# A change to a kernel

A Trainium2 kernel in Tile. Each change is traced through the code before it is run; then its result is given, and at the end why.

## The inputs

From the reference program:

~~~python
D_MODEL = 1024
BATCH = 1
SEQ = 128
DEPTH = 2
DEC_BATCH = 1
DEC_SEQ = 512
PAST_LEN = 128
GRID_W = 64
CHUNK = 16
N_EVEN = (DEPTH + 1) // 2
N_ODD = DEPTH // 2
EPS = 1e-6
H_A = 4
DK_A = 128
DV_A = 128
H_B = 4
DK_B = 64
DV_B = 128
GLA_RANK = 16
GLA_GATE_NORM = 16.0
H_C = 8
DK_C = 128
DV_C = 128
ROPE_BASE = 10000.0
W_A = H_A * DV_A
W_B = H_B * DV_B
W_EVEN = W_A + W_B
W_ODD = H_C * DV_C
EVEN_SPLITS = [H_A * DK_A, W_A, H_A * DK_A, H_A * DK_A, W_A, H_B * DK_B, H_B * DK_B, W_B, W_B, GLA_RANK, GLA_RANK]
EVEN_SPLIT_IDX = np.cumsum(EVEN_SPLITS)[:-1].tolist()
D_IN_EVEN = int(sum(EVEN_SPLITS))
ODD_SPLIT_IDX = [H_C * DK_C, 2 * H_C * DK_C, 2 * H_C * DK_C + W_ODD]
D_IN_ODD = 2 * H_C * DK_C + 2 * W_ODD
kernel_name = "hybrid_hgrn2_gla_retention_diffusion_step"
_drawn_inputs = setup_inputs
def setup_inputs(seed: int = 0) -> dict:
    key = jax.random.key(seed)
    ks = jax.random.split(key, 24)
    f32 = jnp.float32
    nrm = lambda k, shape, s: jax.random.normal(k, shape, f32) * s
    ret_init = jnp.asarray(np.log(2.0 ** (5.0 + np.arange(H_C)) - 1.0), dtype=f32)
    return {
        "x_prompt": nrm(ks[0], (BATCH, SEQ, D_MODEL), 1.0),
        "x_sample": nrm(ks[1], (DEC_BATCH, DEC_SEQ, D_MODEL), 1.0),
        "state_hgrn": nrm(ks[2], (DEC_BATCH, N_EVEN, 2, H_A, DK_A, DV_A), 0.5),
        "state_gla": nrm(ks[3], (DEC_BATCH, N_EVEN, 2, H_B, DK_B, DV_B), 0.5),
        "state_ret": nrm(ks[4], (DEC_BATCH, N_ODD, 2, H_C, DK_C, DV_C), 1.0),
        "c": nrm(ks[5], (DEC_BATCH, D_MODEL), 1.0),
        "c_ctx": nrm(ks[6], (D_MODEL,), 1.0),
        "norm_w": 1.0 + nrm(ks[7], (DEPTH, D_MODEL), 0.02),
        "ada_w": nrm(ks[8], (DEPTH, D_MODEL, 3 * D_MODEL), 0.5 * D_MODEL ** -0.5),
        "ada_b": nrm(ks[9], (DEPTH, 3 * D_MODEL), 0.02),
        "w_in_even": nrm(ks[10], (N_EVEN, D_MODEL, D_IN_EVEN), D_MODEL ** -0.5),
        "hgrn_lb": nrm(ks[11], (N_EVEN + 1, H_A * DK_A), 0.5),
        "gla_gk_w": nrm(ks[12], (N_EVEN, 2, GLA_RANK, H_B * DK_B), GLA_RANK ** -0.5),
        "gla_gk_b": nrm(ks[13], (N_EVEN, 2, H_B * DK_B), 0.02),
        "gn_even": 1.0 + nrm(ks[14], (N_EVEN, W_EVEN), 0.02),
        "w_out_even": nrm(ks[15], (N_EVEN, W_EVEN, D_MODEL), W_EVEN ** -0.5),
        "w_in_odd": nrm(ks[16], (N_ODD, D_MODEL, D_IN_ODD), D_MODEL ** -0.5),
        "ret_decay": ret_init[None, None, :] + nrm(ks[17], (N_ODD, 2, H_C), 0.1),
        "gn_odd": 1.0 + nrm(ks[18], (N_ODD, W_ODD), 0.02),
        "w_out_odd": nrm(ks[19], (N_ODD, W_ODD, D_MODEL), W_ODD ** -0.5),
        "final_norm_w": 1.0 + nrm(ks[20], (D_MODEL,), 0.02),
    }
def setup_inputs(seed=0):
    import zlib
    import numpy as np
    out = dict(_drawn_inputs(seed))
    spreads = {}
    factors = {'state_hgrn': 8.0,
     'state_gla': 8.0,
     'gla_gk_b': 6.083,
     'gn_even': 8.0,
     'gn_odd': 8.0,
     'final_norm_w': 2.94}
    for name, (base, spread) in spreads.items():
        noise = np.random.default_rng([zlib.crc32(name.encode()), seed]).standard_normal(out[name].shape)
        drawn = base * np.exp(spread * noise) if base else spread * noise
        out[name] = __import__('jax').numpy.asarray(drawn.astype(out[name].dtype))
    for name, factor in factors.items():
        out[name] = (out[name] * factor).astype(out[name].dtype)
    return out
~~~

## The kernel

This version passes the check below.

~~~python
from collections import deque
from contextlib import ExitStack
import concourse.bass as bass
import concourse.tile as tile
from concourse import mybir
from concourse._compat import with_exitstack
F32 = mybir.dt.float32
F32R = mybir.dt.float32r
U8 = mybir.dt.uint8
I32 = mybir.dt.int32
AF = mybir.ActivationFunctionType
ALU = mybir.AluOpType
PSUM = bass.MemoryType.PSUM
D = 1024
T = 640
KC = 8
NT = 5
GROUPS = ((0, 256), (256, 384))
EPS = 1e-6
LEVELS = (1, 2, 4, 8, 16, 32, 64)
TILE_ORDER = (2, 3, 4, 0, 1)
C_AQ, C_AI, C_AFF, C_AFB, C_AG = 0, 512, 1024, 1536, 2048
C_BQ, C_BK, C_BV, C_BG, C_BL = 2560, 2816, 3072, 3584, 4096
O_Q, O_K, O_V, O_G = 0, 1024, 2048, 3072
FWD_TILES, BWD_TILES = (0, 1, 2, 3), (0, 2, 3, 4)
LOOK = 4
def group_of(t):
    return (0, t * 128) if t < 2 else (1, (t - 2) * 128)
def ap(view, off, dims):
    return bass.AP(tensor=view.tensor, offset=view.offset + off, ap=[list(view.ap[0])] + [list(d) for d in dims])
@with_exitstack
def hybrid_kernel(
    ctx: ExitStack,
    tc: tile.TileContext,
    x_prompt, x_sample, state_hgrn, state_gla, state_ret, c, c_ctx, norm_w, ada_w, ada_b,
    w_in_even, hgrn_lb, gla_gk_w, gla_gk_b, gn_even, w_out_even, w_in_odd, ret_decay, gn_odd,
    w_out_odd, final_norm_w, k_first, k_mask, k_rope, k_lag, k_ramp,
    y_prompt, y_sample, new_hgrn, new_gla, new_ret,
):
    nc = tc.nc
    V, S, G, PE, SP = nc.vector, nc.scalar, nc.gpsimd, nc.tensor, nc.sync
    MUL, ADD, SUB = ALU.mult, ALU.add, ALU.subtract
    const = ctx.enter_context(tc.tile_pool(name="const", bufs=1))
    hp = ctx.enter_context(tc.tile_pool(name="hp", bufs=1))
    wp = ctx.enter_context(tc.tile_pool(name="wp", bufs=9))
    tok = ctx.enter_context(tc.tile_pool(name="tok", bufs=12))
    misc = ctx.enter_context(tc.tile_pool(name="misc", bufs=2))
    psp = ctx.enter_context(tc.tile_pool(name="psp", bufs=8, space=PSUM))
    dram = ctx.enter_context(tc.tile_pool(name="dram", bufs=1, space=bass.MemoryType.DRAM))
    ctx.enter_context(tc.manual_schedule(engines={mybir.EngineType.PE}))
    def ps(name="ps"):
        return psp.tile([128, 512], F32, tag="ps", name=name)
    def tokt(name):
        return tok.tile([128, D], F32, tag="tok", name=name)
    def t25(name):
        return misc.tile([128, T], F32, tag="t25", name=name, bufs=3)
    x_rows = [x_prompt[0]] + [x_sample[0, 128 * i:128 * i + 128, :] for i in range(4)]
    y_rows = [y_prompt[0]] + [y_sample[0, 128 * i:128 * i + 128, :] for i in range(4)]
    bg, low_bg, clock, deferred = [], [], [0.0], deque()
    def mm(out, lhsT, rhs, share=1, **kw):
        n = 1
        for _, cnt in rhs.ap[1:]:
            n *= cnt
        clock[0] += (max(n, 256) / 2400.0 if lhsT.dtype == F32R else max(n, 128) / 600.0) / share
        PE.matmul(out, lhsT, rhs, **kw)
    def transpose(out, in_):
        clock[0] += 0.109
        PE.transpose(out, in_, ident[0:in_.shape[0], 0:in_.shape[0]])
    def add_bg(gen, delay=0.0, queue=bg):
        queue.append([gen, clock[0] + delay])
    def step(queue):
        e, late = queue[0], len(deferred) if queue is bg else 0
        try:
            e[1] = clock[0] + (next(e[0]) or 0.0)
        except StopIteration:
            queue.pop(0)
            return
        flush(late)
    def flush(n):
        for _ in range(n):
            deferred.popleft()()
    def run(gen):
        for _ in gen:
            while bg and bg[0][1] <= clock[0]:
                step(bg)
            if low_bg and low_bg[0][1] <= clock[0]:
                step(low_bg)
    def drain(left=0, queue=bg):
        while len(queue) > left:
            if queue is bg and low_bg and queue[0][1] > clock[0]:
                step(low_bg)
            clock[0] = max(clock[0], queue[0][1]) if queue is low_bg or not low_bg else clock[0] + 0.3
            if queue[0][1] <= clock[0]:
                step(queue)
        if not left and queue is bg:
            flush(len(deferred))
    cf = const.tile([128, 130], F32, name="cf")
    x_t = [tokt(f"x{t}") for t in range(NT)]
    SP.dma_start(x_t[0], x_rows[0])
    SP.dma_start(cf, k_first)
    ident, sel = cf[:, 0:128], cf[:, 128:130]
    condr = const.tile([16, 128], F32, name="condr")
    nc.scalar.dma_start(condr[0:8, :], c_ctx.rearrange("(k p) -> k p", p=128))
    nc.scalar.dma_start(condr[8:16, :], c.rearrange("o (k p) -> (o k) p", p=128))
    NV = 76
    O_NW, O_LB, O_GKB, O_AB = (0, 8), 16, 24, (28, 52)
    vrows = const.tile([NV, 128], F32, name="vrows")
    ACTQ = nc.scalar
    ACTQ.dma_start(vrows[0:16, :], norm_w.rearrange("l (k p) -> (l k) p", p=128))
    ACTQ.dma_start(vrows[16:24, :], hgrn_lb.rearrange("l (k p) -> (l k) p", p=128))
    ACTQ.dma_start(vrows[24:28, :], gla_gk_b.rearrange("o d (k p) -> (o d k) p", p=128))
    ACTQ.dma_start(vrows[28:76, :], ada_b.rearrange("l (k p) -> (l k) p", p=128))
    mask = const.tile([128, 7, 128], U8, name="mask")
    mhalf = const.tile([128, 1], F32, name="mhalf")
    V.memset(mhalf, -0.5)
    tiny = const.tile([128, 1], F32, name="tiny")
    V.memset(tiny, 1e-38)
    vecs = const.tile([128, NV], F32, name="vecs")
    condp = const.tile([128, KC, 32], F32, name="condp")
    V.memset(condp, 0.0)
    ab = [const.tile([128, 3, KC, 2], F32, name=f"ab{l}") for l in range(2)]
    def rinv(ssum, n, count):
        v = misc.tile([128, 8], F32, tag="rv", name="rv", bufs=3)
        G.tensor_scalar(v[:, :n], ssum, 1.0 / count, EPS, op0=MUL, op1=ADD)
        r = misc.tile([128, 8], F32, tag="rr", name="rr", bufs=3)
        G.tensor_tensor(r[:, :n], v[:, :n], mhalf.to_broadcast([128, n]), op=ALU.pow)
        return r
    specs, loaded, made = [], {}, [0]
    def spec(src):
        specs.append(src)
        return len(specs) - 1
    def raw_load(src):
        raw = wp.tile([128, 512], F32, tag="raw", name="raw", bufs=4)
        r3 = raw.rearrange("p (a b) -> p a b", a=src.shape[1])
        SP.dma_start(r3, src)
        return raw, r3
    def weights(i, look=None):
        while made[0] <= min(i + (LOOK if look is None else look), len(specs) - 1):
            n = made[0]
            src = specs[n]
            raw, _ = raw_load(src)
            wh = wp.tile([128, 512], F32R, tag="wh", name="wh", bufs=8)
            S.copy(wh, raw)
            wl = wp.tile([128, 512], F32R, tag="wl", name="wl", bufs=8)
            G.tensor_tensor(wl, raw, wh.bitcast(F32), op=SUB)
            loaded[n] = tuple(w.rearrange("p (a b) -> p a b", a=src.shape[1]) for w in (wh, wl))
            made[0] += 1
        return loaded[i]
    def fm_spec(w, c0):
        w3 = w.rearrange("(k p) n -> p k n", p=128)
        return [spec(w3[:, 4 * j:4 * j + 4, c0:c0 + 128]) for j in range(2)]
    def tm_spec(w, c0):
        w3 = w.rearrange("(k p) n -> p k n", p=128)
        return [spec(w3[:, j:j + 1, c0:c0 + 512]) for j in range(KC)]
    def group_split(name, g):
        n = GROUPS[g][1]
        return tuple(hp.tile([128, KC, n], F32R, tag=f"{p}{g}", name=f"{name}{p}{g}") for p in "hl")
    def three(out, wh, wl, hh, hl, first, last, swap=False):
        for n, (a, b) in enumerate(((wh, hh), (wh, hl), (wl, hh))):
            if swap:
                a, b = b, a
            mm(out, a, b, start=first and n == 0, stop=last and n == 2)
    def proj_fm(ids, act, use):
        for g in (1, 0):
            n = GROUPS[g][1]
            p = ps("pf")
            hh, hl = act[g]
            for k in range(KC):
                wh, wl = weights(ids[k // 4])
                three(p[:, :n], wh[:, k % 4, :], wl[:, k % 4, :], hh[:, k, :], hl[:, k, :], k == 0, k == KC - 1)
                if k % 2 and k < 7:
                    yield
            use(g, p)
            yield
    def proj_tm(ids, act, use, order=TILE_ORDER):
        for t in order:
            g, o = group_of(t)
            hh, hl = act[g]
            p = ps("pt")
            for k in range(KC):
                wh, wl = weights(ids[k])
                three(p, wh[:, 0, :], wl[:, 0, :], hh[:, k, o:o + 128], hl[:, k, o:o + 128],
                      k == 0, k == KC - 1, swap=True)
                if k % 2 and k < 7:
                    yield
            use(t, p)
            yield
    def ada_load(l, col, pool, **kw):
        w3 = ada_w[l].rearrange("(k p) n -> p k n", p=128)
        for h in range(2):
            t = pool.tile([128, 4, 128], F32, name="araw", **kw)
            SP.dma_start(t, w3[:, 4 * h:4 * h + 4, col:col + 128])
            yield h, t
    def ada_mm(p, n, h, w):
        for kk in range(4):
            mm(p[32 * kk:32 * kk + 32, 128 * n:128 * n + 128], condp[:, 4 * h + kk, :], w[:, kk, :],
               share=4, start=h == 0, stop=h == 1)
    def ada_finish(l, p, parts, k0, nk=None):
        nk = nk or 4 // len(parts)
        nc_ = nk * len(parts)
        row = misc.tile([128, 512], F32, tag="arow", name="arow", bufs=1)
        S.copy(row[:, 0:128 * nc_], p[:, 0:128 * nc_])
        yield 1.0
        q = ps("padv")
        for n in range(nc_):
            mm(q[:, 2 * n:2 * n + 2], row[:, 128 * n:128 * n + 128], sel, start=True, stop=True)
        qv = q[:, 0:2 * nc_].rearrange("p (s k c) -> p s k c", s=len(parts), k=nk)
        bias = vecs[:, O_AB[l]:O_AB[l] + 24].rearrange("p (s k) -> p s k", s=3)
        for i, part in enumerate(parts):
            dst = ab[l][:, part, k0:k0 + nk, :]
            V.tensor_tensor(dst, qv[:, i], bias[:, part, k0:k0 + nk].unsqueeze(2).to_broadcast([128, nk, 2]), op=ADD)
            if part == 1:
                V.tensor_scalar(dst, dst, 1.0, None, op0=ADD)
                nw = vecs[:, O_NW[l] + k0:O_NW[l] + k0 + nk]
                V.tensor_tensor(dst, dst, nw.unsqueeze(2).to_broadcast([128, nk, 2]), op=MUL)
    def ada_stream(l, groups):
        def halves():
            for parts, k0 in groups:
                nk = 4 // len(parts)
                for n in range(4):
                    col = 1024 * parts[n // nk] + 128 * (k0 + n % nk)
                    for h, w in ada_load(l, col, wp, tag="araw", bufs=3):
                        yield n, h, w
        src = halves()
        queue = deque([next(src), next(src)])
        for parts, k0 in groups:
            p = ps("pada")
            for _ in range(8):
                nxt = next(src, None)
                if nxt:
                    queue.append(nxt)
                yield 2.0
                ada_mm(p, *queue.popleft())
            yield from ada_finish(l, p, parts, k0)
            if parts == (2,) and k0:
                yield 1.0
                gate_out(l)
    gate_tiles, gate_dram = {}, {}
    def gate_out(l):
        p = ps("pgate")
        transpose(p[0:16, 0:128], ab[l][:, 2].rearrange("p k c -> p (k c)"))
        rows16 = misc.tile([16, 128], F32, tag="grow", name="grow", bufs=1)
        V.tensor_copy(rows16, p[0:16, 0:128])
        gate_dram[l] = dram.tile([16, 128], F32, name=f"gate{l}")
        ACTQ.dma_start(gate_dram[l], rows16)
    def gate_rows(l):
        gates = gate_tiles[l] = [tokt(f"gate{l}{cc}") for cc in range(2)]
        g = gate_dram[l]
        for cc in range(2):
            ACTQ.dma_start(gates[cc].rearrange("p (k n) -> p k n", k=KC),
                           bass.AP(tensor=g.tensor, offset=g.offset + 128 * cc, ap=[[0, 128], [256, KC], [1, 128]]))
    gated = set()
    def finish_head(l, o, y, gn, col):
        ss = misc.tile([128, 8], F32, tag="ss", name="ss", bufs=3)
        for j, (p, i, _) in enumerate(o):
            junk = misc.tile([128, 128], F32, tag="junk", name="junk", bufs=1)
            S.activation(junk, p[:, 128 * i:128 * i + 128], AF.Square, accum_out=ss[:, j:j + 1])
        r = rinv(ss[:, :len(o)], len(o), 128)
        def finish():
            for j, (p, i, t) in enumerate(o):
                have = (l, col, t) in gated
                gated.add((l, col, t))
                dst = y[t][:, col:col + 128]
                V.scalar_tensor_tensor(dst, p[:, 128 * i:128 * i + 128], r[:, j:j + 1],
                                       dst if have else gn[:, col:col + 128], op0=MUL, op1=MUL)
        deferred.append(finish)
    def gate_use(l, y, gn, c0):
        def use(t, p):
            sg = misc.tile([128, 512], F32, tag="sg", name="sg")
            S.activation(sg, p, AF.Silu)
            have = [(l, c0 + 128 * n, t) in gated for n in range(4)]
            gated.update((l, c0 + 128 * n, t) for n in range(4))
            for a in range(4):
                if a and have[a] == have[a - 1]:
                    continue
                b = a
                while b < 4 and have[b] == have[a]:
                    b += 1
                dst = y[t][:, c0 + 128 * a:c0 + 128 * b]
                V.tensor_tensor(dst, dst if have[a] else gn[:, c0 + 128 * a:c0 + 128 * b],
                                sg[:, 128 * a:128 * b], op=MUL)
        return use
    def y_transposed(y, act, g):
        off, n = GROUPS[g]
        hh, hl = act[g]
        for k in range(KC):
            p = ps("pyt")
            for i in range(n // 128):
                transpose(p[:, 128 * i:128 * i + 128], y[off // 128 + i][:, 128 * k:128 * k + 128])
            S.copy(hh[:, k, :], p[:, :n])
            V.tensor_tensor(hl[:, k, :], p[:, :n], hh[:, k, :].bitcast(F32), op=SUB)
            yield 0.3
    def rms(x, out):
        ss = misc.tile([128, 8], F32, tag="ss", name="ssx", bufs=3)
        S.activation(out, x, AF.Square, accum_out=ss[:, 0:1])
        return rinv(ss[:, 0:1], 1, D)
    def normed(x, out, junk=None):
        V.tensor_scalar(out, x, rms(x, out if junk is None else junk)[:, 0:1], None, op0=MUL)
    def modulate(l, xn, act, g):
        off, n = GROUPS[g]
        hh, hl = act[g]
        for k in range(KC):
            p = ps("pxt")
            for i in range(n // 128):
                transpose(p[:, 128 * i:128 * i + 128], xn[off // 128 + i][:, 128 * k:128 * k + 128])
            f = t25("hf")
            for a, b, cc in (((0, 128, 0), (128, 256, 1)) if g == 0 else ((0, n, 1),)):
                S.activation(f[:, a:b], p[:, a:b], AF.Identity, scale=ab[l][:, 1, k, cc:cc + 1],
                             bias=ab[l][:, 0, k, cc:cc + 1])
            V.tensor_copy(hh[:, k, :], f[:, :n])
            V.tensor_tensor(hl[:, k, :], f[:, :n], hh[:, k, :].bitcast(F32), op=SUB)
            yield 0.3
    def out_use(l, half, xres, after):
        def use(t, p):
            sl = slice(512 * half, 512 * half + 512)
            tmp = misc.tile([128, 512], F32, tag="sg", name="go")
            V.tensor_tensor(tmp, p, gate_tiles[l][0 if t == 0 else 1][:, sl], op=MUL)
            V.tensor_tensor(xres[t][:, sl], xres[t][:, sl], tmp, op=ADD)
            if half:
                after(t)
        return use
    def states(kv, s, decay, st, out):
        for n in range(3):
            V.scalar_tensor_tensor(s[:, 0, n + 1, :], s[:, 0, n, :], decay(0, n + 1),
                                   kv[0][:, 128 * (n + 1):128 * (n + 2)], op0=MUL, op1=ADD)
            m = 3 - n
            V.scalar_tensor_tensor(s[:, 1, m - 1, :], s[:, 1, m, :], decay(1, m + 1),
                                   kv[1][:, 128 * m:128 * (m + 1)], op0=MUL, op1=ADD)
        for d in range(2):
            S.copy(st[:, d, :], kv[d][:, 0:128])
        ACTQ.dma_start(out, st)
    def kv_products(heads, kt, vcol):
        kv = [ps("pkv") for _ in range(2)]
        for d, tiles in enumerate((FWD_TILES, BWD_TILES)):
            for i, t in enumerate(tiles):
                for (a, b), vc in zip(heads, vcol):
                    mm(kv[d][a:b, 128 * i:128 * i + 128], kt[:, d, i, a:b], v_t[t][:, vc:vc + 128],
                              start=True, stop=True)
        return kv
    def outputs(l, heads, am, vcol, ycol, qd, s, y, gn):
        for g in (1, 0):
            off, n = GROUPS[g]
            os_ = [[(p, i, off // 128 + i) for i in range(n // 128)] for p in [ps("po") for _ in heads]]
            for i in range(n // 128):
                t, cols = off // 128 + i, slice(128 * i, 128 * i + 128)
                for o, A, vc in zip(os_, am, vcol):
                    mm(o[i][0][:, cols], A[:, t, :], v_t[t][:, vc:vc + 128], start=True, stop=t == 0)
                for d in range(2 if t else 0):
                    for o, (a, b) in zip(os_, heads):
                        mm(o[i][0][:, cols], qd(a, b, d, t), s[a:b, d, t - 1, :], share=len(heads),
                           start=False, stop=d == 1)
            for o, yc in zip(os_, ycol):
                finish_head(l, o, y, gn, yc)
            yield 0.5
    w0, w1 = w_in_even[0], w_in_odd[0]
    ids_bv = tm_spec(w0, C_BV)
    ids_b = [(fm_spec(w0, C_BQ + 128 * r), fm_spec(w0, C_BK + 128 * r)) for r in range(2)]
    ids_ai = tm_spec(w0, C_AI)
    ids_h = [[fm_spec(w0, cc + 128 * h) for cc in (C_AQ, C_AFF, C_AFB)] for h in range(4)]
    ids_bg = tm_spec(w0, C_BG)
    ids_ag = tm_spec(w0, C_AG)
    ids_o0 = [tm_spec(w_out_even[0], 512 * half) for half in range(2)]
    ids_v = [tm_spec(w1, O_V + 512 * half) for half in range(2)]
    ids_qk = [(fm_spec(w1, O_Q + 128 * h), fm_spec(w1, O_K + 128 * h)) for h in range(8)]
    ids_g = [tm_spec(w1, O_G + 512 * half) for half in range(2)]
    ids_o1 = [tm_spec(w_out_odd[0], 512 * half) for half in range(2)]
    def ada_first(k):
        chunks = []
        for part in range(2):
            t = tokt("ada").rearrange("p (k n) -> p k n", k=KC)
            col = 1024 * part + 128 * k
            SP.dma_start(t, ada_w[0].rearrange("(k p) n -> p k n", p=128)[:, :, col:col + 128])
            chunks.append(t)
        return chunks
    def ada_first_mm(k, chunks):
        p = ps("pada")
        for n, t in enumerate(chunks):
            for h in range(2):
                ada_mm(p, n, h, t[:, 4 * h:4 * h + 4, :])
        return ada_finish(0, p, (0, 1), k, 1)
    first = ExitStack()
    front = first.enter_context(tc.tile_pool(name="front", bufs=1))
    xnt = [front.tile([128, 4, T], F32, name=f"xnt{half}") for half in range(2)]
    junk = front.tile([128, D], F32, name="junk")
    act = [group_split("h0", g) for g in range(2)]
    def first_h(k, g):
        off, n = GROUPS[g]
        f = xnt[k // 4][:, k % 4, off:off + n]
        for a, b, cc in ((0, 128, 0), (128, 256, 1)) if g == 0 else ((0, n, 1),):
            V.tensor_scalar(f[:, a:b], f[:, a:b], ab[0][:, 1, k, cc:cc + 1], ab[0][:, 0, k, cc:cc + 1],
                            op0=MUL, op1=ADD)
        hh, hl = act[g]
        S.copy(hh[:, k, :], f)
        V.tensor_tensor(hl[:, k, :], f, hh[:, k, :].bitcast(F32), op=SUB)
    def x_square(t):
        return rms(x_t[t], junk)
    def x_scaled(t, r):
        V.tensor_scalar(x_t[t], x_t[t], r[:, 0:1], None, op0=MUL)
    def x_turned(t):
        for half in range(2):
            p = ps("pxt")
            for i in range(4):
                transpose(p[:, 128 * i:128 * i + 128], x_t[t][:, 512 * half + 128 * i:512 * half + 128 * i + 128])
            (S.copy if half else V.tensor_copy)(xnt[half][:, :, 128 * t:128 * t + 128],
                                                p.rearrange("p (k n) -> p k n", k=4))
    SP.dma_start(x_t[1], x_rows[1])
    chunks = {0: ada_first(0)}
    for t in range(2, NT):
        SP.dma_start(x_t[t], x_rows[t])
    weights(ids_bv[0], 0)
    chunks[1] = ada_first(1)
    weights(ids_bv[1], 0)
    chunks[2] = ada_first(2)
    with tc.manual_schedule(engines={mybir.EngineType.Activation, mybir.EngineType.DVE, mybir.EngineType.Pool}):
        p = ps("pv")
        transpose(p[:, 0:16], condr)
        S.activation(condp[:, :, 0:2], p[:, 0:16].rearrange("p (c k) -> p k c", c=2), AF.Silu)
        transpose(p[:, 128:128 + NV], vrows)
        V.tensor_copy(vecs, p[:, 128:128 + NV])
        r = [x_square(t) for t in range(2)]
        fin = ada_first_mm(0, chunks[0])
        next(fin)
        for t in range(NT):
            x_scaled(t, r[t])
            if t == 1:
                for _ in fin:
                    pass
            x_turned(t)
            r += [x_square(i) for i in ((2,), (3, 4), (), (), ())[t]]
        first_h(0, 0)
        first_h(0, 1)
        fin = ada_first_mm(1, chunks[1])
        next(fin)
    pv = [ps(f"pbv{t}") for t in range(NT)]
    for k in range(KC):
        wh, wl = weights(ids_bv[k], 1 if k < 6 else LOOK)
        if k + 3 < KC:
            chunks[k + 3] = ada_first(k + 3)
        for t in range(NT):
            g, o = group_of(t)
            three(pv[t], wh[:, 0, :], wl[:, 0, :], act[g][0][:, k, o:o + 128], act[g][1][:, k, o:o + 128],
                  k == 0, k == KC - 1, swap=True)
            if k + 1 < KC and t == 0:
                for _ in fin:
                    pass
                first_h(k + 1, 0)
                first_h(k + 1, 1)
            if k + 2 < KC and t == 1:
                fin = ada_first_mm(k + 2, chunks[k + 2])
                next(fin)
    first.close()
    rows_e = ExitStack()
    rows = rows_e.enter_context(tc.tile_pool(name="rows_e", bufs=1))
    lbv = const.tile([128, 4], F32, name="lbv")
    clb = const.tile([128, 4], F32, name="clb")
    nclb = const.tile([128, 4], F32, name="nclb")
    V.tensor_tensor(lbv, vecs[:, O_LB:O_LB + 4], vecs[:, O_LB + 4:O_LB + 8], op=SUB)
    S.activation(clb, lbv, AF.Sigmoid, scale=-1.0)
    S.activation(lbv, lbv, AF.Sigmoid)
    V.tensor_scalar(nclb, clb, -1.0, None, op0=MUL)
    v_t = [tokt(f"v{t}") for t in range(NT)]
    for t in range(NT):
        V.tensor_copy(v_t[t][:, 512:1024], pv[t])
    mask32 = tokt("mask32").bitcast(I32)[:, 0:896]
    ACTQ.dma_start(mask32, k_mask)
    V.tensor_copy(mask, mask32.rearrange("p (h t) -> p h t", h=7))
    gkw = tokt("gkw")[:, 0:512].rearrange("p (d n) -> p d n", d=2)
    G.memset(gkw, 0.0)
    for gg in range(4):
        for d in range(2):
            ACTQ.dma_start(gkw[32 * gg + 16 * d:32 * gg + 16 * d + 16, d, :], gla_gk_w[0, d])
    wbl = tokt("wbl")[:, 0:256].rearrange("p (k n) -> p k n", k=KC)
    ACTQ.dma_start(wbl, w0.rearrange("(k p) n -> p k n", p=128)[:, :, C_BL:C_BL + 32])
    add_bg(ada_stream(0, [((2,), 0), ((2,), 4)]), queue=low_bg)
    add_bg(ada_stream(1, [((0, 1), 2 * j) for j in range(4)] + [((2,), 0), ((2,), 4)]), queue=low_bg)
    def log_sigmoid(z, lg, n, name):
        np_ = z.shape[0]
        az, e, u, w2, pl = (misc.tile([np_, 16], F32, tag=f"ls{i}", name="ls" + name, bufs=1)[:, :n] for i in range(5))
        S.activation(az, z, AF.Abs)
        S.activation(e, az, AF.Sigmoid, scale=-1.0)
        S.activation(u, az, AF.Sigmoid)
        V.reciprocal(u, u)
        V.tensor_tensor(e, e, u, op=MUL)
        V.tensor_scalar(u, e, 2.0, None, op0=ADD)
        V.reciprocal(u, u)
        V.tensor_tensor(u, u, e, op=MUL)
        V.tensor_tensor(w2, u, u, op=MUL)
        V.tensor_scalar(pl, w2, 1.0 / 17.0, None, op0=MUL)
        for m in (15, 13, 11, 9, 7, 5, 3):
            V.scalar_tensor_tensor(pl, pl, 1.0 / m, w2, op0=ADD, op1=MUL)
        V.scalar_tensor_tensor(pl, pl, 1.0, u, op0=ADD, op1=MUL)
        V.tensor_scalar(lg, z, 0.0, None, op0=ALU.min)
        V.scalar_tensor_tensor(lg, pl, -2.0, lg, op0=MUL, op1=ADD)
    def exp_neg(x, r):
        S.activation(r, x, AF.Sigmoid, scale=-1.0)
        S.activation(x, x, AF.Sigmoid)
        V.reciprocal(r, r)
        V.tensor_tensor(x, x, r, op=MUL)
    dk = const.tile([128, 32], F32, name="dk")
    pt = dram.tile([8, 128, 257], F32, name="pt")
    def decays():
        lags = tokt("lags")
        zb, z8 = lags[:, 800:816], lags[0:8, 816:818]
        ACTQ.dma_start(zb, ret_decay.rearrange("o d h -> o (d h)").to_broadcast([128, 16]))
        ACTQ.dma_start(z8, ret_decay.rearrange("o d h -> (o h) d"))
        ACTQ.dma_start(lags[:, 0:2], k_ramp)
        ACTQ.dma_start(lags[0:8, 2:773], k_lag)
        lg = misc.tile([128, 16], F32, tag="lg", name="lg", bufs=1)
        log_sigmoid(zb, lg, 16, "b")
        for d in range(2):
            V.tensor_scalar(dk[:, 8 * d:8 * d + 8], lg[:, 8 * d:8 * d + 8], lags[:, d:d + 1], None, op0=MUL)
        V.tensor_scalar(dk[:, 16:32], lg, 128.0, None, op0=MUL)
        rk = misc.tile([128, 32], F32, tag="rk", name="rk", bufs=1)
        exp_neg(dk, rk)
        l8 = misc.tile([8, 2], F32, tag="l8", name="l8", bufs=1)
        log_sigmoid(z8, l8, 2, "r")
        tab, rt = t25("tab")[0:8, 0:257], t25("rt")[0:8, 0:257]
        V.tensor_scalar(tab, lags[0:8, 2:259], l8[:, 0:1], None, op0=MUL)
        V.scalar_tensor_tensor(tab, lags[0:8, 259:516], l8[:, 1:2], tab, op0=MUL, op1=ADD)
        exp_neg(tab, rt)
        V.tensor_tensor(tab, tab, lags[0:8, 516:773], op=ADD)
        ACTQ.dma_start(pt, tab.unsqueeze(1).to_broadcast([8, 128, 257]))
    def prepare(Q, q, g1):
        G.tensor_tensor(Q[:, 0, :], q, g1[:, 0, :], op=MUL)
        G.tensor_tensor(Q[:, 1, :], q, g1[:, 1, :], op=MUL)
    def row(q, g1, K, Q, diag, heads, vcol, ycol, s0, out, y_t, gn):
        kf, qf = (X.rearrange("p a t -> p (a t)") for X in (K, Q))
        s = rows.tile([128, 2, 4, 128], F32, tag="S", name="S")
        for d, n in ((0, 0), (1, 3)):
            ACTQ.dma_start(s[:, d, n, :], s0[d])
        am = [rows.tile([128, NT, 128], F32, tag="A", name="A", bufs=2) for _ in heads]
        g = [g1]
        def scores(kmat, qv):
            xs = [[ps("px") for _ in GROUPS] for _ in heads]
            for t in TILE_ORDER:
                gr, o = group_of(t)
                for (a, b), x in zip(heads, xs):
                    mm(x[gr][:, o:o + 128], kmat[a:b, 128 * t:128 * t + 128], qv(a, b, 128 * t),
                       share=len(heads), start=True, stop=True)
            return [(A[:, off // 128:(off + n) // 128, :], x[gr][:, :n].rearrange("p (t s) -> p t s", s=128))
                    for A, x in zip(am, xs) for gr, (off, n) in reversed(list(enumerate(GROUPS)))]
        def kmix(h):
            km = t25("km")
            S.copy(km.rearrange("p (n b h) -> p n b h", b=2, h=h),
                   ap(kf, 0, ([2 * h, T // (2 * h)], [T + h, 2], [1, h])))
            return km
        def merge(h):
            nb, nn = T // (2 * h), T // h
            th = g[0].rearrange("p d n -> p (d n)")
            keys = ap(kf, 0, ([T + h, 2], [2 * h, nb], [1, h]))
            V.tensor_tensor(keys, keys, ap(th, 1, ([nn - 1, 2], [2, nb], [0, h])), op=MUL)
            queries = ap(qf, h, ([T - h, 2], [2 * h, nb], [1, h]))
            V.tensor_tensor(queries, queries, ap(th, 0, ([nn + 1, 2], [2, nb], [0, h])), op=MUL)
            t2 = rows.tile([128, 2, nb], F32, tag=f"T{2 * h}", name=f"T{2 * h}")
            V.tensor_tensor(t2, ap(th, 0, ([nn, 2], [2, nb])), ap(th, 1, ([nn, 2], [2, nb])), op=MUL)
            g[0] = t2
        km = kmix(1)
        kmat, dscale = diag
        for A, x in scores(kmat, lambda a, b, o: q[a:b, o:o + 128]):
            S.activation(A, x, AF.Copy, scale=dscale)
        for n, h in enumerate(LEVELS):
            xs = scores(km, lambda a, b, o: ap(qf[a:b], T + o, ([2 * h, 64 // h], [h - T, 2], [1, h])))
            merge(h)
            if h < 64:
                km = kmix(2 * h)
            for A, x in xs:
                V.copy_predicated(A, mask[:, n, :].unsqueeze(1).to_broadcast(list(A.shape)), x)
            yield D_LEVEL
        kt = tokt("kt").rearrange("p (d t n) -> p d t n", d=2, t=4)
        for d, tiles in enumerate((FWD_TILES, BWD_TILES)):
            p = ps("pkt")
            for i, t in enumerate(tiles):
                transpose(p[:, 128 * i:128 * i + 128], K[:, d, 128 * t:128 * t + 128])
            S.copy(kt[:, d], p.rearrange("p (t n) -> p t n", t=4))
        yield D_KT
        kv = kv_products(heads, kt, vcol)
        st = rows.tile([128, 2, 128], F32, tag="st", name="st")
        t128 = g[0]
        states(kv, s, lambda d, t: t128[:, d, t:t + 1], st, out)
        yield D_KV
        yield from outputs(0, heads, am, vcol, ycol, lambda a, b, d, t: Q[a:b, d, 128 * t:128 * t + 128], s, y_t, gn)
    def new_KQ():
        return tuple(rows.tile([128, 2, T], F32, tag=n, name=n, bufs=2) for n in "KQ")
    def new_q():
        return rows.tile([128, T], F32, tag="q", name="q", bufs=2)
    def new_g():
        return rows.tile([128, 2, T], F32, tag="T1", name="T1", bufs=2)
    gla = []
    for r in range(2):
        (K, Q), q = new_KQ(), new_q()
        def use_bq(g, p, q=q):
            off, n = GROUPS[g]
            S.activation(q[:, off:off + n], p[:, :n], AF.Copy, scale=0.125)
        def use_bk(g, p, K=K):
            off, n = GROUPS[g]
            V.tensor_copy(K[:, 0, off:off + n], p[:, :n])
            S.copy(K[:, 1, off:off + n], p[:, :n])
        run(proj_fm(ids_b[r][0], act, use_bq))
        run(proj_fm(ids_b[r][1], act, use_bk))
        gla.append((K, Q, q, new_g()))
    low = t25("low")
    for g, (off, n) in enumerate(GROUPS):
        p = ps("plow")
        for k in range(KC):
            gg = k % 4
            for part in range(2):
                mm(p[32 * gg:32 * gg + 32, :n], wbl[:, k, :], act[g][part][:, k, :].bitcast(F32), share=4,
                   start=k < 4 and part == 0, stop=k >= 4 and part == 1)
        S.copy(low[:, off:off + n], p[:, :n])
    def gla_gates(r):
        K, Q, q, g1 = gla[r]
        e = Q
        for d in range(2):
            b = vecs[:, O_GKB + 2 * d + r:O_GKB + 2 * d + r + 1]
            for g, (off, n) in enumerate(GROUPS):
                p = ps("pz")
                mm(p[:, :n], gkw[:, d, 128 * r:128 * r + 128], low[:, off:off + n], start=True, stop=True)
                S.activation(e[:, d, off:off + n], p[:, :n], AF.Abs, bias=b)
                V.tensor_scalar(g1[:, d, off:off + n], p[:, :n], b, 0.0, op0=ADD, op1=ALU.min)
        S.activation(e, e, AF.Exp, scale=-1.0)
        S.activation(e, e, AF.Ln, bias=1.0)
        V.tensor_tensor(g1, g1, e, op=SUB)
        y0 = [t25("y0") for d in range(2)]
        for d in range(2):
            S.activation(y0[d], g1[:, d, :], AF.Exp, scale=1.0 / 16.0)
        for d in range(2):
            S.activation(e[:, d, :], y0[d], AF.Ln, bias=tiny)
        V.scalar_tensor_tensor(e, g1, 1.0 / 16.0, e, op0=MUL, op1=SUB)
        for d in range(2):
            V.scalar_tensor_tensor(g1[:, d, :], e[:, d, :], 1.0, y0[d], op0=ADD, op1=MUL)
        prepare(Q, q, g1)
    gla_gates(0)
    gla_gates(1)
    y_t = [tokt(f"y{t}") for t in range(NT)]
    gn = tokt("gn")
    ACTQ.dma_start(gn, gn_even[0:1, :].to_broadcast([128, D]))
    for r in range(2):
        K, Q, q, g1 = gla[r]
        s0 = [state_gla[0, 0, d, 2 * r:2 * r + 2].rearrange("h k v -> (h k) v") for d in range(2)]
        cols = [512 + 256 * r, 640 + 256 * r]
        add_bg(row(q, g1, K, Q, (K[:, 0, :], 2.0), [(0, 64), (64, 128)], cols, cols, s0,
                   new_gla[0, 0, :, 2 * r:2 * r + 2].rearrange("d h k v -> (h k) d v"), y_t, gn), D_GLA + 8.0 * r)
    def v_use(t, p):
        S.copy(v_t[t][:, 0:512], p)
    run(proj_tm(ids_ai, act, v_use))
    for h in range(4):
        q = new_q()
        def use_aq(g, p, q=q):
            off, n = GROUPS[g]
            S.activation(q[:, off:off + n], p[:, :n], AF.Silu)
        run(proj_fm(ids_h[h][0], act, use_aq))
        drain(1)
        g1 = new_g()
        def use_af(d, g1=g1):
            def use(g, p):
                off, n = GROUPS[g]
                S.activation(g1[:, d, off:off + n], p[:, :n], AF.Sigmoid)
            return use
        run(proj_fm(ids_h[h][1], act, use_af(0)))
        run(proj_fm(ids_h[h][2], act, use_af(1)))
        K, Q = new_KQ()
        V.tensor_scalar(K, g1,
                        nclb[:, h:h + 1], clb[:, h:h + 1], op0=MUL, op1=ADD)
        V.tensor_scalar(g1, g1, clb[:, h:h + 1], lbv[:, h:h + 1], op0=MUL, op1=ADD)
        ks = t25("ks")
        G.tensor_tensor(ks, K[:, 0, :], K[:, 1, :], op=ADD)
        prepare(Q, q, g1)
        add_bg(row(q, g1, K, Q, (ks, 1.0), [(0, 128)], [128 * h], [128 * h], [state_hgrn[0, 0, d, h] for d in range(2)],
                   new_hgrn[0, 0, :, h].rearrange("d k v -> k d v"), y_t, gn), D_PREP)
    run(proj_tm(ids_bg, act, gate_use(0, y_t, gn, 512)))
    run(proj_tm(ids_ag, act, gate_use(0, y_t, gn, 0)))
    drain()
    xres = [tokt(f"xr{t}") for t in range(NT)]
    for t in TILE_ORDER:
        SP.dma_start(xres[t], x_rows[t])
    yact = [None, group_split("y0", 1)]
    for _ in y_transposed(y_t, yact, 1):
        pass
    gate_rows(0)
    rows_e.close()
    decays()
    x1 = dram.tile([NT, 128, D], F32, name="x1")
    xn1 = {}
    def after0(t):
        SP.dma_start(x1[t], xres[t])
        xn1[t] = tokt("xn")
        normed(xres[t], xn1[t])
    def out_and_next(l, ids, y, yact, xres, after, nxt):
        yact[0] = group_split(f"y{l}", 0)
        add_bg(y_transposed(y, yact, 0))
        run(proj_tm(ids[0], yact, out_use(l, 0, xres, after), order=(2, 3, 4)))
        drain()
        run(proj_tm(ids[0], yact, out_use(l, 0, xres, after), order=(0, 1)))
        run(proj_tm(ids[1], yact, out_use(l, 1, xres, after), order=(2, 3, 4, 0)))
        if nxt:
            nxt()
        run(proj_tm(ids[1], yact, out_use(l, 1, xres, after), order=(1,)))
        drain()
    act1 = [None, None]
    def next1():
        act1[1] = group_split("h1", 1)
        add_bg(modulate(1, xn1, act1, 1), 1.0)
    out_and_next(0, ids_o0, y_t, yact, xres, after0, next1)
    drain(queue=low_bg)
    rows = ctx.enter_context(tc.tile_pool(name="rows_o", bufs=1))
    cs = rows.tile([128, 2, 512], F32, name="cs")
    ACTQ.dma_start(cs, k_rope.rearrange("p (c t) -> p c t", c=2))
    cos, sin = cs[:, 0, :], cs[:, 1, :]
    dm3 = rows.tile([128, 8, 128], F32, name="dm3")
    ACTQ.dma_start(dm3, bass.AP(tensor=pt.tensor, offset=pt.offset + 128, ap=[[256, 128], [128 * 257, 8], [1, 128]]))
    qdec = [rows.tile([128, 8, 128], F32, name=f"qdec{d}") for d in range(2)]
    for d, off in enumerate((129, 0)):
        ACTQ.dma_start(qdec[d], bass.AP(tensor=pt.tensor, offset=pt.offset + off, ap=[[0, 128], [128 * 257, 8], [1, 128]]))
    gn1 = tokt("gn1")
    ACTQ.dma_start(gn1, gn_odd[0:1, :].to_broadcast([128, D]))
    v1_t = [tokt(f"v1{t}") for t in range(NT)]
    y1 = [tokt(f"y1{t}") for t in range(NT)]
    v_t[:] = v1_t
    def v1_use(half):
        def use(t, p):
            S.copy(v1_t[t][:, 512 * half:512 * half + 512], p)
        return use
    run(proj_tm(ids_v[0], act1, v1_use(0), order=(2,)))
    act1[0] = group_split("h1", 0)
    add_bg(modulate(1, xn1, act1, 0), 1.0)
    run(proj_tm(ids_v[0], act1, v1_use(0), order=(3, 4)))
    drain()
    run(proj_tm(ids_v[0], act1, v1_use(0), order=(0, 1)))
    run(proj_tm(ids_v[1], act1, v1_use(1)))
    def rope(h, qk):
        rot = rows.tile([128, 2, 512], F32, tag="rot", name="rot", bufs=1)
        for b in range(4):
            ACTQ.dma_start(rot[32 * b:32 * b + 32], qk[32 * (b ^ 1):32 * (b ^ 1) + 32, :, 128:T])
        lat = qk[:, :, 128:T]
        V.tensor_tensor(lat, lat, cos.unsqueeze(1).to_broadcast([128, 2, 512]), op=MUL)
        V.tensor_tensor(rot, rot, sin.unsqueeze(1).to_broadcast([128, 2, 512]), op=MUL)
        V.tensor_tensor(lat, lat, rot, op=ADD)
        qd = rows.tile([128, 2, 4, 128], F32, tag="qd", name="qd", bufs=2)
        for d in range(2):
            V.tensor_tensor(qd[:, d], qk[:, 0, 128:T].rearrange("p (t n) -> p t n", t=4),
                            qdec[d][:, h, :].unsqueeze(1).to_broadcast([128, 4, 128]), op=MUL)
        return qd
    def ret_row(h, qk, qd):
        s = rows.tile([128, 2, 4, 128], F32, tag="S", name="S")
        for d, n in ((0, 0), (1, 3)):
            ACTQ.dma_start(s[:, d, n, :], state_ret[0, 0, d, h])
        A = rows.tile([128, NT, 128], F32, tag="A", name="A", bufs=2)
        kt = tokt("kt").rearrange("p (d t n) -> p d t n", d=2, t=4)
        for g in (1, 0):
            off, n = GROUPS[g]
            p, pk = ps("px"), ps("pkt")
            for i in range(n // 128):
                t = off // 128 + i
                mm(p[:, 128 * i:128 * i + 128], qk[:, 1, 128 * t:128 * t + 128], qk[:, 0, 128 * t:128 * t + 128],
                   start=True, stop=True)
            for i in range(n // 128):
                t = off // 128 + i
                transpose(pk[:, 128 * i:128 * i + 128], qk[:, 1, 128 * t:128 * t + 128])
            V.tensor_tensor(A[:, off // 128:(off + n) // 128, :], p[:, :n].rearrange("p (t s) -> p t s", s=128),
                            dm3[:, h, :].unsqueeze(1).to_broadcast([128, n // 128, 128]), op=MUL)
            p3 = pk[:, :n].rearrange("p (t s) -> p t s", s=128)
            for d, (dst, src) in enumerate((((2, 4), (0, 2)), ((1, 4), (0, 3))) if g else (((0, 2), (0, 2)), ((0, 1), (0, 1)))):
                S.activation(kt[:, d, dst[0]:dst[1], :], p3[:, src[0]:src[1], :], AF.Copy,
                             scale=dk[:, 8 * d + h:8 * d + h + 1])
        yield D_KT
        kv = kv_products([(0, 128)], kt, [128 * h])
        st = rows.tile([128, 2, 128], F32, tag="st", name="st")
        states(kv, s, lambda d, t: dk[:, 16 + 8 * d + h:17 + 8 * d + h], st, new_ret[0, 0, :, h].rearrange("d k v -> k d v"))
        yield D_KV
        yield from outputs(1, [(0, 128)], [A], [128 * h], [128 * h], lambda a, b, d, t: qd[:, d, t - 1, :], s, y1, gn1)
    for h in range(8):
        drain(1)
        qk = rows.tile([128, 2, T], F32, tag="qk", name="qk", bufs=3)
        def use_q1(g, p, qk=qk):
            off, n = GROUPS[g]
            S.copy(qk[:, 0, off:off + n], p[:, :n])
        def use_k1(g, p, qk=qk):
            off, n = GROUPS[g]
            S.activation(qk[:, 1, off:off + n], p[:, :n], AF.Copy, scale=128.0 ** -0.5)
        run(proj_fm(ids_qk[h][0], act1, use_q1))
        run(proj_fm(ids_qk[h][1], act1, use_k1))
        add_bg(ret_row(h, qk, rope(h, qk)), D_ROPE)
    run(proj_tm(ids_g[0], act1, gate_use(1, y1, gn1, 0)))
    run(proj_tm(ids_g[1], act1, gate_use(1, y1, gn1, 512)))
    drain()
    xres1 = [tokt(f"xr1{t}") for t in range(NT)]
    for t in TILE_ORDER:
        SP.dma_start(xres1[t], x1[t])
    yact1 = [None, group_split("y1", 1)]
    for _ in y_transposed(y1, yact1, 1):
        pass
    gate_rows(1)
    fw = tokt("fw")
    ACTQ.dma_start(fw, final_norm_w.unsqueeze(0).to_broadcast([128, D]))
    def after1(t):
        yo = tokt("yo")
        r = rms(xres1[t], yo)
        V.scalar_tensor_tensor(yo, xres1[t], r[:, 0:1], fw, op0=MUL, op1=MUL)
        SP.dma_start(y_rows[t], yo)
    out_and_next(1, ids_o1, y1, yact1, xres1, after1, None)
D_LEVEL, D_KT, D_KV, D_GLA, D_PREP, D_ROPE = 3.2, 2.0, 2.0, 16.0, 6.0, 9.0
_INS = ['x_prompt', 'x_sample', 'state_hgrn', 'state_gla', 'state_ret', 'c', 'c_ctx', 'norm_w', 'ada_w', 'ada_b',
        'w_in_even', 'hgrn_lb', 'gla_gk_w', 'gla_gk_b', 'gn_even', 'w_out_even', 'w_in_odd', 'ret_decay', 'gn_odd',
        'w_out_odd', 'final_norm_w']
_OUTS = [(1, 128, 1024), (1, 512, 1024), (1, 1, 2, 4, 128, 128), (1, 1, 2, 4, 64, 128), (1, 1, 2, 8, 128, 128)]
def _constants():
    import numpy as np
    i = np.arange(128)
    first = np.zeros((128, 130), np.float32)
    first[:, 0:128] = np.eye(128)
    for g in range(4):
        for cc in range(2):
            first[32 * g + cc, 128 + cc] = 1.0
    mask = np.stack([((i[:, None] // (2 * h)) == (i[None, :] // (2 * h))) & ((i[:, None] // h) != (i[None, :] // h))
                     for h in LEVELS], 1).astype(np.int32).reshape(128, 7 * 128)
    t = np.arange(512)
    inv = (np.float32(10000.0) ** (-np.arange(0, 64, 2, dtype=np.float32) / np.float32(64))).astype(np.float32)
    pos = np.where(i[:, None] < 64, t[None, :] // 64, t[None, :] % 64).astype(np.float32)
    ang = (pos * inv[i % 32][:, None]).astype(np.float32).astype(np.float64)
    rope = np.concatenate([np.cos(ang), np.sin(ang) * np.where(i % 64 < 32, -1.0, 1.0)[:, None]], 1).astype(np.float32)
    j = np.arange(-128, 129)
    lag = np.tile(np.concatenate([np.maximum(j, 0), np.maximum(-j, 0), j == 0]).astype(np.float32), (8, 1))
    ramp = np.stack([127 - i, i], 1).astype(np.float32)
    return [("k_first", first), ("k_mask", mask), ("k_rope", rope), ("k_lag", lag), ("k_ramp", ramp)]
def kernel(**inputs):
    import numpy as np
    import concourse.bacc as bacc
    from concourse.bass_utils import run_bass_kernel_spmd
    nc = bacc.Bacc("TRN2", target_bir_lowering=False, num_devices=1)
    arrays, args = {}, []
    for name, a in [(n, inputs[n]) for n in _INS] + _constants():
        a = np.ascontiguousarray(a)
        arrays[f"in_{name}_dram"] = a
        args.append(nc.dram_tensor(f"in_{name}_dram", a.shape, mybir.dt.from_np(a.dtype), kind="ExternalInput").ap())
    for i, shape in enumerate(_OUTS):
        args.append(nc.dram_tensor(f"out_{i}_dram", shape, F32, kind="ExternalOutput").ap())
    with tile.TileContext(nc) as tc:
        hybrid_kernel(tc, *args)
    r = run_bass_kernel_spmd(nc, [arrays], core_ids=[0])
    return tuple(r.results[0][f"out_{i}_dram"] for i in range(len(_OUTS)))
~~~

## The check

Each version is built for the chip and then run in the instruction-level simulator with its race detector on. The run must end, and the outputs must be finite and agree with the reference within bounds. A version can fail by a data race, a semaphore race, a deadlock, NaN or inf, wrong values, a read of memory that it has not written, or a refusal by the build. The simulator fills memory that was never written with NaN and refuses most reads of bytes that still belong to an earlier tile. Tile gives a tile its slot at its first write; tiles of one tag take their slots in the order in which the code first writes them, while other ready work may be reordered; a deadlock over slots is found when the kernel is built.

## Change 1, to the kernel above

~~~diff
--- before.py
+++ after.py
@@ -113,6 +113,8 @@
     mask = const.tile([128, 7, 128], U8, name="mask")
     mhalf = const.tile([128, 1], F32, name="mhalf")
     V.memset(mhalf, -0.5)
+    eps = const.tile([128, 1], F32, name="eps")
+    V.memset(eps, EPS)
     tiny = const.tile([128, 1], F32, name="tiny")
     V.memset(tiny, 1e-38)
     vecs = const.tile([128, NV], F32, name="vecs")
@@ -310,15 +312,11 @@
             V.tensor_copy(hh[:, k, :], f[:, :n])
             V.tensor_tensor(hl[:, k, :], f[:, :n], hh[:, k, :].bitcast(F32), op=SUB)
             yield 0.3
-    def out_use(l, half, xres, after):
-        def use(t, p):
-            sl = slice(512 * half, 512 * half + 512)
-            tmp = misc.tile([128, 512], F32, tag="sg", name="go")
-            V.tensor_tensor(tmp, p, gate_tiles[l][0 if t == 0 else 1][:, sl], op=MUL)
-            V.tensor_tensor(xres[t][:, sl], xres[t][:, sl], tmp, op=ADD)
-            if half:
-                after(t)
-        return use
+    def add_out(l, t, p, x, cols, n):
+        tmp = misc.tile([128, 512], F32, tag="sg", name="go")[:, :n]
+        V.tensor_tensor(tmp, p[:, :n], gate_tiles[l][0 if t == 0 else 1][:, cols], op=MUL)
+        V.tensor_tensor(x[:, cols], x[:, cols], tmp, op=ADD)
+        return tmp
     def states(kv, s, decay, st, out):
         for n in range(3):
             V.scalar_tensor_tensor(s[:, 0, n + 1, :], s[:, 0, n, :], decay(0, n + 1),
@@ -685,22 +683,27 @@
         SP.dma_start(x1[t], xres[t])
         xn1[t] = tokt("xn")
         normed(xres[t], xn1[t])
-    def out_and_next(l, ids, y, yact, xres, after, nxt):
+    def out_start(l, ids, y, yact, use):
         yact[0] = group_split(f"y{l}", 0)
         add_bg(y_transposed(y, yact, 0))
-        run(proj_tm(ids[0], yact, out_use(l, 0, xres, after), order=(2, 3, 4)))
+        run(proj_tm(ids[0], yact, use, order=(2, 3, 4)))
         drain()
-        run(proj_tm(ids[0], yact, out_use(l, 0, xres, after), order=(0, 1)))
-        run(proj_tm(ids[1], yact, out_use(l, 1, xres, after), order=(2, 3, 4, 0)))
-        if nxt:
-            nxt()
-        run(proj_tm(ids[1], yact, out_use(l, 1, xres, after), order=(1,)))
-        drain()
+        run(proj_tm(ids[0], yact, use, order=(0, 1)))
     act1 = [None, None]
     def next1():
         act1[1] = group_split("h1", 1)
         add_bg(modulate(1, xn1, act1, 1), 1.0)
-    out_and_next(0, ids_o0, y_t, yact, xres, after0, next1)
+    def out0(half):
+        def use(t, p):
+            add_out(0, t, p, xres[t], slice(512 * half, 512 * half + 512), 512)
+            if half:
+                after0(t)
+        return use
+    out_start(0, ids_o0, y_t, yact, out0(0))
+    run(proj_tm(ids_o0[1], yact, out0(1), order=(2, 3, 4, 0)))
+    next1()
+    run(proj_tm(ids_o0[1], yact, out0(1), order=(1,)))
+    drain()
     drain(queue=low_bg)
     rows = ctx.enter_context(tc.tile_pool(name="rows_o", bufs=1))
     cs = rows.tile([128, 2, 512], F32, name="cs")
@@ -792,12 +795,35 @@
     gate_rows(1)
     fw = tokt("fw")
     ACTQ.dma_start(fw, final_norm_w.unsqueeze(0).to_broadcast([128, D]))
-    def after1(t):
-        yo = tokt("yo")
-        r = rms(xres1[t], yo)
-        V.scalar_tensor_tensor(yo, xres1[t], r[:, 0:1], fw, op0=MUL, op1=MUL)
-        SP.dma_start(y_rows[t], yo)
-    out_and_next(1, ids_o1, y1, yact1, xres1, after1, None)
+    sums = {}
+    def out1(t, p, c0, n):
+        x, cols = xres1[t], slice(c0, c0 + n)
+        tmp = add_out(1, t, p, x, cols, n)
+        ss = misc.tile([128, 2], F32, tag="sq", name="sq", bufs=4)
+        S.activation(tmp, x[:, cols], AF.Square, scale=1.0 / 32.0, accum_out=ss[:, 0:1])
+        G.tensor_tensor(ss[:, 1:2], ss[:, 0:1], sums[t][:, 1:2] if t in sums else eps, op=ADD)
+        sums[t] = ss
+        if c0 + n < D:
+            V.tensor_tensor(x[:, cols], x[:, cols], fw[:, cols], op=MUL)
+            return
+        r = misc.tile([128, 8], F32, tag="rr", name="rr", bufs=3)[:, 0:1]
+        G.tensor_tensor(r, ss[:, 1:2], mhalf, op=ALU.pow)
+        S.activation(x[:, 0:c0], x[:, 0:c0], AF.Copy, scale=r)
+        ACTQ.dma_start(y_rows[t][:, 0:c0], x[:, 0:c0])
+        V.scalar_tensor_tensor(x[:, cols], x[:, cols], r, fw[:, cols], op0=MUL, op1=MUL)
+        SP.dma_start(y_rows[t][:, cols], x[:, cols])
+    def out1_half(half):
+        return lambda t, p: out1(t, p, 512 * half, 512)
+    out_start(1, ids_o1, y1, yact1, out1_half(0))
+    run(proj_tm(ids_o1[1], yact1, out1_half(1), order=(2, 3, 4, 0)))
+    for part in range(2):
+        p = ps("pt")
+        for k in range(KC):
+            wh, wl = weights(ids_o1[1][k])
+            cols = slice(256 * part, 256 * part + 256)
+            three(p[:, 0:256], wh[:, 0, cols], wl[:, 0, cols], yact1[0][0][:, k, 128:256], yact1[0][1][:, k, 128:256],
+                  k == 0, k == KC - 1, swap=True)
+        out1(1, p, 512 + 256 * part, 256)
 D_LEVEL, D_KT, D_KV, D_GLA, D_PREP, D_ROPE = 3.2, 2.0, 2.0, 16.0, 6.0, 9.0
 _INS = ['x_prompt', 'x_sample', 'state_hgrn', 'state_gla', 'state_ret', 'c', 'c_ctx', 'norm_w', 'ada_w', 'ada_b',
         'w_in_even', 'hgrn_lb', 'gla_gk_w', 'gla_gk_b', 'gn_even', 'w_out_even', 'w_in_odd', 'ret_decay', 'gn_odd',
~~~

### Trace

1. The hunks in order.
 - Hunk 1: new `eps`, [128,1] in `const`, filled by `V.memset(eps, EPS)`.
 - Hunk 2: `out_use` becomes `add_out(l, t, p, x, cols, n)`, which keeps tag "sg" and returns `tmp`.
 - Hunk 3: `out_and_next` becomes `out_start` plus inline calls. Layer 0 uses `out0(half)`.
 - Hunk 4: `after1` and its "tok" tile `yo` are removed. `out1` adds tag "sq" (misc, `bufs=4`, [128,2]), a dict `sums`, tag "rr" from a second place, and output stores on two queues. Token tile 1 of the second half is split into two 256-column products.

2. `eps`: is it written before its first read? The memset stands beside that of `mhalf`, long before layer 1, and covers [128,1], the whole tile. The read is the GpSimd `tensor_tensor` in `out1`, with an SBUF operand of shape [128,1], and Tile orders it after the VectorE memset. Closed.

3. `add_out`, layer 0: `slice(512 * half, 512 * half + 512)` with n=512 gives the old operands `p[:, :512]`, the gate slice and `x[:, cols]`. `after0(t)` still follows when `half` is 1. One PSUM input per VectorE instruction, as PSUM allows. Closed.

4. Layer 0 call order: first `group_split`, `add_bg`, tiles (2,3,4), `drain()`, tiles (0,1) through `out_start`; then half 1 on (2,3,4,0), `next1()`, tile (1), `drain()`. This is the removed function's sequence, with `next1` in the place of `nxt()`. `act1` and `next1` are defined before the calls. Closed.

5. Layer 1, arithmetic of the norm. `scale=1.0 / 32.0` before Square gives x²/1024, so `accum_out` is the slice's share of the mean. The first slice adds `eps`; later ones add the previous running total in column 1. At the end column 1 is mean + 1e-6, and `pow` with `mhalf` gives its inverse root. For t=1 the slices are 0:512, 512:768 and 768:1024, so three terms. Square reads `x[:, cols]` before the product with `fw` overwrites it, and Tile tracks that write after read. The values are right.

6. Final scaling. For t other than 1, `c0` is 512 at the last slice: columns 0:512 already hold x·fw and `AF.Copy` scales them by `r`; columns 512:1024 get x·r·fw. For t=1 the last `c0` is 768, and 0:512 and 512:768 were both multiplied by `fw`. Every column is stored once. The `scale=r` operand is a [128,1] pointer, which ScalarE's activation takes per partition, as the Trainium skill's page "ScalarE: Activation LUTs" states. Closed.

7. The split matmul. `yact1[0][0][:, k, 128:256]` is group 0 (256 tokens), so columns 128:256 are tile 1. With `swap=True` it is the stationary operand and `wh[:, 0, cols]` with 256 columns moves. Output is `p[:, 0:256]`, 1 KiB, within one bank. `start` is true only at k=0, n=0 of each part, and each part has its own `ps` tile. The weights `ids_o1[1]` are the last 8 specs; "wh" and "wl" have 8 slots, so after `made` reaches the end all 8 stay live for the second pass. Closed.

8. Tag "sq": how many of its tiles are live together? The tile is allocated once per call of `out1`, and the dict carries it forward by `sums[t] = ss`. It is read in the next call for the same t by `sums[t][:, 1:2] if t in sums else eps`.
 - Half 0 runs in order (2, 3, 4), then (0, 1). Call 1 (t=2) makes sq1, call 2 (t=3) sq2, call 3 (t=4) sq3, call 4 (t=0) sq4, call 5 (t=1) sq5.
 - Half 1 starts with t=2, call 6, which makes sq6 and reads sq1 column 1.
 - So sq1 has its last reader in call 6, sq2 in call 7, sq3 in call 8, sq4 in call 9, sq5 in call 10.
 After call 4 all four slots are held by sq1 to sq4, each with a read still to come.

9. Does a slot come free for sq5? Its first write is the `accum_out=ss[:, 0:1]` of call 5, and that needs the release of one of sq1 to sq4. Each release depends on all accessors of its tile. The earliest is sq1, whose last accessor is the GpSimd add of call 6:
 `G.tensor_tensor(ss[:, 1:2], ss[:, 0:1], sums[t][:, 1:2] ...)`.
 That add reads `ss[:, 0:1]` of sq6 and writes sq6, so it waits for the Square of call 6, which is sq6's first write. sq6 is of the same tag and comes after sq5 in code order, so it cannot take a slot before sq5. The chain is: sq5 waits for the release of sq1; the release waits for the add of call 6; the add waits for sq6; sq6 waits for sq5. It closes on itself.

10. Could reordering break the cycle? Other ready work may move, but tiles of one tag get their first writes in code order, and even if sq6 went before sq5 it too would find four held slots. For sq2, sq3 and sq4 the last readers need sq7, sq8 and sq9, later still. Could the tile be dropped from the dict earlier? `sums[t]` is keyed by t and overwritten only in half 1; the release follows the accessors in any case. The cycle stands on every schedule. Half 1 needs the old and new tile of one t together as well, so the peak is six where four exist.

11. Do the other tags close similarly? "rr" has three slots and `r` is used up within its own call: Copy and `scalar_tensor_tensor` read it, and no later call does. "sg" has two slots; `tmp` is last written by the Square in the same call. `yo` is gone from "tok", so pressure there falls. These close.

12. Is anything refused at tracing, before the slots are assigned? GpSimd instructions read only SBUF tiles; `accum_out` is an fp32 [128,1] slice as in `rms`; the store slices `y_rows[t][:, 0:c0]` match `x[:, 0:c0]` in shape. The new constant and the 8-byte rows of "sq" are tiny. No earlier refusal is seen.

13. Weighing: the values, operands and PSUM use of the new path hold, and the layer 0 refactor is the same sequence. The one fault is the count of "sq" slots: five running sums must survive from half 0 to half 1, with four slots. It is certain on every schedule and is met when the kernel is built, before any value is computed. The forecast is a deadlock over slots.

Verdict before the run: it deadlocks (chance of passing: 3 in 100).

### Result

The version deadlocked.

~~~text
DeadlockException: Deadlock detected!
Tile sq_7962 (needed by I-7963, InstActivation from kernel.py::803) is waiting for a slot of tag 'sq' (without tag= or offset=, a tile's tag is its name) of pool 'misc' (bufs=4); all of that tag's slots are held by sq_7809, sq_7861, sq_7898, sq_7930.
Tile go_8052 (needed by I-8053, InstTensorTensor from kernel.py::317) is waiting for a slot of tag 'sg' of pool 'misc' (bufs=2); all of that tag's slots are held by go_7959, go_8015.
If the tiles on a line above must be live at the same time, raise bufs= for their tag or give some of them another tag.
  line 863, in kernel: with tile.TileContext(nc) as tc:
~~~

## Trying a fix

Steps 8 and 9 found this: sq_7962 is the fifth running sum, and sq_7809, sq_7861, sq_7898 and sq_7930 are the four that hold `bufs=4`. The "sg" line for go_8052 follows from it. The repair must supply step 11's peak, six slots.

~~~diff
--- before.py
+++ after.py
@@ -800,5 +800,5 @@
         x, cols = xres1[t], slice(c0, c0 + n)
         tmp = add_out(1, t, p, x, cols, n)
-        ss = misc.tile([128, 2], F32, tag="sq", name="sq", bufs=4)
+        ss = misc.tile([128, 2], F32, tag="sq", name="sq", bufs=6)
         S.activation(tmp, x[:, cols], AF.Square, scale=1.0 / 32.0, accum_out=ss[:, 0:1])
         G.tensor_tensor(ss[:, 1:2], ss[:, 0:1], sums[t][:, 1:2] if t in sums else eps, op=ADD)
~~~

Five sums survive half 0 and the sixth tile finds a free slot; its add then releases the first sum for the seventh, and so on through the two extra slices of tile 1. The Squares can run, so the "sg" tiles free too. Two more 8-byte rows, padded to 32 bytes, are the only space cost. A second fault in the split product or final scaling could have been hidden, but the printed operands show none. Chance of passing: 92 in 100.

The patched version passed the check.

The run confirms that six slots end the deadlock and that the outputs agree with the reference; it was not run on a chip. The patch cures the fault for the check and gives up no part of the change. A tag per token tile with two slots each should also serve, untested. Two slips: "step 11's peak" is step 10's, and of "the two extra slices of tile 1" only one is extra: it has three, the others two.

## Why change 1 failed

A tile keeps its slot until its last accessor, and tiles of one tag are first written in code order. The message names the four tiles that hold the slots and the tile that waits; the code shows that each of the four is read again in half 1. So a tag needs as many slots as tiles that are alive together, here the carried sums plus the one being written. Before the change, `after1` wrote and read its norm statistic within one call, so no such tile crossed from one call to the next.

On a chip. The build stops while the instructions are being ordered, so no program exists and nothing reaches a chip.

The trace in hindsight. The forecast was right. Steps 8 and 9 decided it, and step 10 gives the peak of six that the patched version supplies.

Step 11 holds, although the message also lists tag "sg" as waiting with both slots held. The Square that writes `tmp` is itself blocked, so its tile is not released. That stall follows from "sq" and goes with it in the patched version, which leaves "sg" at two slots.

The patched version also bears out steps 2, 6 and 7, on `eps`, the scale operand and the split product, in the simulator.

To carry over. When a change carries pool tiles from one pass of a loop to the next, count the most tiles of the tag that are alive together, the one being written included, against `bufs` of that tag.
